# Hybrid layer: sparse attention, state-space heads and squared-ReLU MLP

A Trainium2 kernel in Tile, and a series of changes to it. Each change is traced through the code, then its result is given.

The kernel runs one layer for 256 tokens of width 2048. `operands` streams weights by DMA into `raw` and splits them into an F32R pair `hi` and `lo` inside a `w2` tile; `product` and `product_t` accumulate three partial products per contraction block in PSUM. Generators started by `spawn` and advanced by `step` place the attention, index, convolution and state-space work between those matmuls, with the tensor engine kept in program order. The MLP runs as `up` and `down`, and `add` folds each result into the residual `xr`. The framework derives the semaphores from the tiles' accesses, and tiles of one tag share a fixed number of slots.

## The inputs

The reference program's inputs, by name, type and shape:

~~~text
x: float32 [1, 256, 2048]
g_mix: float32 [1, 2048]
w_in: float32 [1, 2048, 5728]
conv_w: float32 [1, 4, 1536]
conv_b: float32 [1, 1536]
dt_bias: float32 [1, 16]
a_log: float32 [1, 16]
d_skip: float32 [1, 16]
g_ssd: float32 [1, 1024]
g_q: float32 [1, 128]
g_k: float32 [1, 128]
g_kidx: float32 [1, 64]
w_out: float32 [1, 2048, 2048]
g_mlp: float32 [1, 2048]
w_up: float32 [1, 2048, 8192]
w_down: float32 [1, 8192, 2048]
~~~

## The kernel

This version passes the check below.

~~~python
from contextlib import ExitStack
import numpy as np
import concourse.bass as bass
import concourse.tile as tile
from concourse import mybir
from concourse._compat import with_exitstack
F32 = mybir.dt.float32
F32R = mybir.dt.float32r
I32 = mybir.dt.int32
AF = mybir.ActivationFunctionType
OP = mybir.AluOpType
AX = mybir.AxisListType
P = 128
D = 2048
T = 256
NB = T // P
KT = D // P
DFF = 8192
EPS = 1e-6
NEG = -3.0e38
TAKEN = -3.4e38
MASKED = -1.0e30
TOPK = 64
HP = 600
WARM = 9
WB = 5
RB = 4
SPARE = 64
SHIFT = 16
RUN = 4
STRIDE = 16
Z0, XBC0, DT0, Q0, K0, V0, QI0, KI0, WI0, END = (
    0, 1024, 2560, 2576, 3600, 4112, 4624, 5648, 5712, 5728)
M0W = 304
IN_BLOCKS = [
    ("k", [(K0, V0)]),
    ("m0", [(KI0, END), (DT0, Q0), (V0, V0 + 208)]),
    ("qi", [(QI0, KI0)]),
    ("xbc", [(XBC0, DT0)]),
    ("m1", [(V0 + 208, QI0)]),
    ("q0", [(Q0, Q0 + 512)]),
    ("q1", [(Q0 + 512, K0)]),
    ("z0", [(Z0, Z0 + 512)]),
    ("z1", [(Z0 + 512, XBC0)]),
]
PAIRED = ("qi", "xbc")
VC = {}
_at = 0
for _n, _w in (("g_mix", 16), ("conv_w", 48), ("conv_b", 12), ("g_ssd", 8), ("g_mlp", 16), ("g_q", 1), ("g_k", 1), ("g_ki", 1)):
    VC[_n] = _at
    _at += _w
NVC = _at
VR = {}
_at = 0
for _n, _w in (("dt_bias", 16), ("a_log", 16), ("d_skip", 16)):
    VR[_n] = _at
    _at += _w
NVR = _at
@with_exitstack
def hymba_kernel(ctx: ExitStack, tc: tile.TileContext, xn, xt, w_in, w_out, w_up, w_down, vcol, vrow, out):
    nc = tc.nc
    ctx.enter_context(tc.manual_schedule(engines={nc.tensor.engine}))
    keep = ctx.enter_context(tc.tile_pool(name="keep", bufs=1))
    wts = ctx.enter_context(tc.tile_pool(name="wts", bufs=1))
    small = ctx.enter_context(tc.tile_pool(name="small", bufs=2))
    ps = ctx.enter_context(tc.tile_pool(name="ps", bufs=4, space=bass.MemoryType.PSUM))
    mid_stack = ExitStack()
    mid = mid_stack.enter_context(tc.tile_pool(name="mid", bufs=1))
    u4 = dict(tag="u4", bufs=6)
    u2 = dict(tag="u2", bufs=6)
    Y = dict(k=20, q=8, cb=11, pv=3, gate0=10, gate1=7, res=3, rr=16, conv=9, sc=2, dec=3, y=3)
    tasks = []
    done = set()
    def advance(t):
        try:
            t[1] = next(t[0])
        except StopIteration:
            tasks.remove(t)
            done.add(t[2])
    def spawn(task, name):
        tasks.append([task, 0, name])
        advance(tasks[-1])
    def step():
        for t in list(tasks):
            if isinstance(t[1], int) and t[1] > 0:
                t[1] -= 1
            elif not isinstance(t[1], str) or t[1] in done:
                advance(t)
    def need(name):
        while name not in done:
            step()
    def vcp(name, i=0):
        return vc[:, VC[name] + i:VC[name] + i + 1]
    def operands(src, n, load=None, shift=0, parts=2):
        pitch = (n + 63) // 64 * 64
        with tc.high_priority(offset=HP):
            raw = wts.tile([P, parts, pitch], F32, name="raw", tag="raw", bufs=RB)
            both = wts.tile([P, 2 * parts * pitch + SPARE], F32R, name="w2", tag="w2", bufs=WB)
            hi, lo = (both[:, shift + i * parts * pitch:shift + (i + 1) * parts * pitch]
                      .rearrange("p (k c) -> p k c", k=parts)[:, :, :n] for i in range(2))
            src = src.rearrange("p (k c) -> p k c", k=parts)
            step = parts if load is None else 1
            for i in range(0, parts, step):
                s = slice(i, i + step)
                nc.sync.dma_start(raw[:, s, :n], src[:, s])
                if load is not None:
                    load()
                nc.scalar.copy(hi[:, s], raw[:, s, :n])
                nc.vector.tensor_tensor(lo[:, s], raw[:, s, :n], hi[:, s].bitcast(F32), op=OP.subtract)
        return hi, lo
    other = []
    def mp(name):
        other.append(name)
        return ps.tile([P, 512], F32, name=name, tag="mid")
    def accumulator():
        return ps.tile([P, 512], F32, name="acc", tag="acc")
    def walk(a):
        return a.rearrange("p (c k i) -> p k c i", k=STRIDE // RUN, i=RUN)
    def product(src, n, left, load=None, tail=None):
        acc = [accumulator(), accumulator()]
        last = KT if tail is None else KT - 4
        def part(kt, out, b, wh, wl):
            s = slice(b * P, (b + 1) * P)
            ah, al = left(kt)
            free = tail is not None
            if not free:
                out, wh, wl = walk(out), walk(wh), walk(wl)
            nc.tensor.matmul(out, ah[:, s], wh, start=(kt == 0), stop=False, skip_group_check=free)
            nc.tensor.matmul(out, al[:, s], wh, start=False, stop=False, skip_group_check=free)
            nc.tensor.matmul(out, ah[:, s], wl, start=False, stop=(kt == KT - 1), skip_group_check=free)
        kept = []
        halves = [slice(0, n // 2), slice(n // 2, n)]
        if tail is not None:
            acc.append(mp("acc_t"))
        for kt in range(KT):
            if kt % 2 == 0:
                hi, lo = operands(src[kt // 2], n, load, SHIFT if tail is None else SPARE - SHIFT)
            wh, wl = hi[:, kt % 2], lo[:, kt % 2]
            if tail is None:
                for b in range(NB):
                    part(kt, acc[b][:, :n], b, wh, wl)
            elif kt < last:
                for c in halves if kt else [slice(0, n)]:
                    part(kt, acc[0][:, c], 0, wh[:, c], wl[:, c])
                for i, c in enumerate(halves):
                    part(kt, acc[1 + i][:, c], 1, wh[:, c], wl[:, c])
            else:
                kept.append((kt, wh, wl))
            step()
        if tail is not None:
            for kt, wh, wl in kept:
                for c in halves:
                    part(kt, acc[0][:, c], 0, wh[:, c], wl[:, c])
            tail(0, slice(0, n), acc[0])
            for i, c in enumerate(halves):
                for kt, wh, wl in kept:
                    part(kt, acc[1 + i][:, c], 1, wh[:, c], wl[:, c])
                tail(1, c, acc[1 + i][:, c])
        other.append("product")
        return acc
    def product_t(src, right):
        acc = accumulator().rearrange("p (c t) -> p c t", c=2)
        for i in range(4):
            hi, lo = operands(src[i], 1024, shift=SHIFT, parts=1)
            c = i % 2
            for k in range(8):
                kt = 8 * (i // 2) + k
                x = right(kt)
                s = slice(k * P, (k + 1) * P)
                todo = [(hi, 0, 0, T), (lo, 0, 0, T), (hi, 0, T, T)]
                if other:
                    other.clear()
                    todo[:1] = [(hi, 0, 0, P), (hi, P, P, T - P)]
                for j, (w, at, fr, n) in enumerate(todo):
                    nc.tensor.matmul(acc[:, c, at:at + n], w[:, 0, s], x[:, fr:fr + n], start=(i + k + j == 0),
                                     stop=(i >= 2 and k == 7 and j == len(todo) - 1), skip_group_check=True)
                if k % 4 == 3:
                    step()
        return acc
    ones = keep.tile([P, P], F32, name="ones")
    nc.gpsimd.memset(ones, 1.0)
    warm = small.tile([P, 1], F32, name="warm")
    nc.scalar.activation(warm, ones[:, :1], AF.Exp)
    pt = ps.tile([P, 512], F32, name="ps_w", tag="mid")
    for i in range(WARM):
        nc.tensor.matmul(pt[:, :P], ones, ones, start=True, stop=True)
    vc = keep.tile([P, NVC], F32, name="vc")
    keep.tile([P, 48], F32, name="gap0")
    hx = keep.tile([P, KT, 2 * T], F32R, name="hx")
    keep.tile([P, 16], F32, name="gap1")
    room = keep.tile([P, 4096], F32, name="room", tag="xr")
    x_done = []
    n_done = []
    ss1 = keep.tile([P, NB, 4], F32, name="ss1")
    def load_x():
        kt = len(x_done)
        xT = mid.tile([P, T], F32, name="xT", **u4)
        x_done.append(xT)
        nc.sync.dma_start(xT, xt[:, kt, :])
        if kt == 0:
            nc.scalar.dma_start(vc, vcol)
        nc.scalar.activation(hx[:, kt, :T], xT, AF.Copy, scale=vcp("g_mix", kt))
        nc.vector.scalar_tensor_tensor(hx[:, kt, T:], xT, vcp("g_mix", kt), hx[:, kt, :T].bitcast(F32),
                                       op0=OP.mult, op1=OP.subtract)
    def load_n():
        n_done.append(None)
        if len(n_done) % 2 == 0 and len(n_done) <= 8:
            j = len(n_done) // 2 - 1
            t = mid.tile([P, NB, 512], F32, name="xrow", **u4)
            nc.sync.dma_start(t, xn[:, :, 512 * j:512 * j + 512])
            for b in range(NB):
                nc.scalar.activation(t[:, b, :], t[:, b, :], AF.Square, accum_out=ss1[:, b, j:j + 1])
    def h_left(kt):
        return hx[:, kt, :T], hx[:, kt, T:]
    in_off = {}
    off = 0
    for name, cols in IN_BLOCKS:
        n = sum(b - a for a, b in cols)
        in_off[name] = (off, n)
        off += n * D
    def in_block(name, load=None):
        o, n = in_off[name]
        src = w_in[o:o + n * D].rearrange("(g p c) -> g p c", g=8, p=P)
        return product(src, n, h_left, load)
    def in_pair(name, i):
        o = in_off[name][0] + i * 256 * D
        return product_t(w_in[o:o + 256 * D].rearrange("(h p c) -> h p c", h=4, p=P), lambda kt: hx[:, kt, :])
    first_of_all = tc.high_priority()
    first_of_all.__enter__()
    jp = keep.tile([P, P], I32, name="jp")
    nc.gpsimd.iota(jp, pattern=[[1, P]], base=0, channel_multiplier=-1)
    ident = keep.tile([P, P], F32, name="ident")
    nc.vector.tensor_scalar(ident, jp, 0.0, None, op0=OP.is_equal)
    le = keep.tile([P, P], F32, name="le")
    nc.vector.tensor_scalar(le, jp, 0.0, None, op0=OP.is_ge)
    gt = keep.tile([P, P], F32, name="gt")
    nc.vector.tensor_scalar(gt, jp, 0.0, None, op0=OP.is_lt)
    gtr = keep.tile([P, P], F32R, name="gtr")
    nc.vector.tensor_copy(gtr, gt)
    neg = keep.tile([P, T], F32, name="neg")
    nc.vector.memset(neg[:, :P], 0.0)
    nc.vector.tensor_scalar(neg[:, P:], jp, 0.0, NEG, op0=OP.is_gt, op1=OP.mult)
    first_of_all.__exit__(None, None, None)
    def rsqrt(dst, src, scale, name, v=nc.vector):
        shape = list(src.shape)
        h = small.tile(shape, F32, name=f"rx_{name}", tag="rx")
        v.tensor_scalar(h, src, 0.5 * scale, 0.5 * EPS, op0=OP.mult, op1=OP.add)
        y = small.tile(shape, I32, name=f"ry_{name}", tag="ry")
        v.tensor_scalar(y, h.bitcast(I32), -0.5, float(0x5F3759DF - (1 << 22) - (1 << 31)), op0=OP.mult, op1=OP.add)
        yf = y.bitcast(F32)
        t = small.tile(shape, F32, name=f"rt_{name}", tag="rt")
        for it in range(3):
            v.tensor_tensor(t, yf, yf, op=OP.mult)
            v.tensor_tensor(t, t, h, op=OP.mult)
            v.tensor_scalar(t, t, 1.5, None, op0=OP.subtract)
            v.tensor_tensor(dst if it == 2 else yf, t, yf, op=OP.mult)
    rstd = keep.tile([P, NB], F32, name="rstd")
    rrow = mid.tile([P, T], F32, name="rrow")
    vr = keep.tile([P, 48], F32, name="vr")
    def stats():
        nc.sync.dma_start(vr, vrow)
        sst1 = small.tile([P, NB], F32, name="sst1", tag="sst1")
        nc.vector.tensor_reduce(out=sst1, in_=ss1, axis=AX.X, op=OP.add)
        rsqrt(rstd, sst1, 1.0 / D, "x", nc.vector)
        done.add("rstd")
        dg = mid.tile([P, NB, P], F32, name="dg", **u2)
        for b in range(NB):
            nc.vector.tensor_scalar(dg[:, b, :], ident, rstd[:, b:b + 1], None, op0=OP.mult)
        yield Y["rr"]
        pt = mp("ps_r")
        for b in range(NB):
            nc.tensor.matmul(pt[:, b * P:(b + 1) * P], ones, dg[:, b, :], start=True, stop=True)
        nc.scalar.copy(rrow, pt[:, :T])
    def evac(dst, src, b):
        nc.scalar.activation(dst, src, AF.Copy, scale=rstd[:, b:b + 1])
    xdt = room[:, :2048].rearrange("p (c x) -> p c x", c=NB)
    v = room[:, 2048:3072].rearrange("p (c x) -> p c x", c=NB)
    kT = room[:, 3072:].rearrange("p (h k) -> p h k", h=4)
    def transposes(src, n, name):
        pt = mp(f"pt_{name}")
        for i in range(n):
            nc.tensor.transpose(pt[:, i * P:(i + 1) * P], src[:, i * P:(i + 1) * P], ident)
        return pt
    def head_norm(acc, dst, gain, name):
        if name[0] != "k":
            yield "rstd"
        s4 = small.tile([P, NB, 4], F32, name="s4", tag="s4")
        r4 = small.tile([P, NB, 4], F32, name="r4", tag="r4")
        src = []
        for b in range(NB):
            t = mid.tile([P, 512], F32, name="qn", **u2)
            src.append(t)
            if name[0] == "k":
                nc.scalar.copy(t, acc[b])
            else:
                evac(t, acc[b], b)
            sq = mid.tile([P, 512], F32, name="sq", **u2)
            nc.scalar.activation(sq, t, AF.Square)
            nc.vector.tensor_reduce(out=s4[:, b, :], in_=sq.rearrange("p (h d) -> p h d", h=4), axis=AX.X, op=OP.add)
        if name[0] == "k":
            yield "rstd"
            for _ in range(2):
                nc.vector.tensor_tensor(s4, s4, rstd[:, :, None].to_broadcast([P, NB, 4]), op=OP.mult)
        rsqrt(r4, s4, 1.0 / P, name)
        if name[0] == "k":
            nc.vector.tensor_tensor(r4, r4, rstd[:, :, None].to_broadcast([P, NB, 4]), op=OP.mult)
        for b in range(NB):
            s3 = src[b].rearrange("p (h d) -> p h d", h=4)
            nc.vector.tensor_tensor(s3, s3, r4[:, b, :, None].to_broadcast([P, 4, P]), op=OP.mult)
        yield Y[name[0]]
        for b in range(NB):
            p = transposes(src[b], 4, name)
            nc.scalar.activation(dst[b], p.rearrange("p (h t) -> p h t", h=4), AF.Copy, scale=gain)
            yield 0
    sm = [mid.tile([P, 96], F32, name=f"sm{b}") for b in range(NB)]
    kss = keep.tile([P, NB], F32, name="kss")
    krs = keep.tile([P, NB], F32, name="krs")
    kih = mid.tile([P, T], F32R, name="kih")
    kil = mid.tile([P, 2, T], F32R, name="kil")
    qis = []
    wis = mid.tile([P, NB, 16], F32, name="wis")
    def index_keys():
        for b in range(NB):
            j = small.tile([P, 64], F32, name="kj", tag="kj")
            nc.scalar.activation(j, sm[b][:, :64], AF.Square, accum_out=kss[:, b:b + 1])
        rsqrt(krs, kss, 1.0 / 64, "ki")
        kd = []
        for b in range(NB):
            kd.append(mid.tile([P, 2, 64], F32, name=f"kd{b}", **u2))
            for r in range(2):
                nc.vector.tensor_scalar(kd[b][:, r, :], sm[b][:, :64], krs[:, b:b + 1], None, op0=OP.mult)
            nc.vector.tensor_scalar(wis[:, b, :], sm[b][:, 64:80], rstd[:, b:b + 1], 0.25, op0=OP.mult, op1=OP.mult)
        yield 7
        pt = mp("ps_ki")
        for b in range(NB):
            nc.tensor.transpose(pt[:, b * P:(b + 1) * P], kd[b].rearrange("p r d -> p (r d)"), ident)
        nc.vector.tensor_scalar(kih, pt[:, :T], vcp("g_ki"), None, op0=OP.mult)
        for i in range(2):
            s, o = slice(64 * i, 64 * i + 64), slice(64 - 64 * i, 128 - 64 * i)
            nc.vector.scalar_tensor_tensor(kil[s, i, :], pt[s, :T], vcp("g_ki")[s], kih[s].bitcast(F32),
                                           op0=OP.mult, op1=OP.subtract)
            nc.gpsimd.memset(kil[o, i, :].bitcast(F32), 0.0)
    def index_queries(acc):
        st = mid.tile([P, 4, T], F32R, name="qis", **u4)
        qis.append(st)
        s4 = st.rearrange("p (c r) t -> p c r t", r=2)
        for i in range(2):
            s, o = slice(64 * i, 64 * i + 64), slice(64 - 64 * i, 128 - 64 * i)
            nc.scalar.copy(s4[s, :, i, :], acc[s])
            nc.vector.tensor_tensor(s4[o, :, i, :], acc[s], s4[s, :, i, :].bitcast(F32), op=OP.subtract)
    def row(n, w=16):
        return vr[:, VR[n]:VR[n] + w]
    dt = mid.tile([P, NB, 16], F32, name="dt")
    adt = mid.tile([P, NB, 16], F32, name="adt")
    adh = mid.tile([P, NB, 16], F32R, name="adh")
    adl = mid.tile([P, NB, 16], F32R, name="adl")
    dst_ = mid.tile([P, 16], F32, name="dstate")
    eac = mid.tile([P, 16], F32, name="eac")
    def rates():
        ea = mid.tile([P, 16], F32, name="ea")
        nc.scalar.activation(ea, row("a_log"), AF.Exp)
        e = mid.tile([P, NB, 16], F32, name="sp_e")
        for b in range(NB):
            nc.vector.tensor_tensor(dt[:, b, :], sm[b][:, 80:96], row("dt_bias"), op=OP.add)
        na = mid.tile([P, NB, 16], F32, name="sp_a")
        nc.vector.scalar_tensor_tensor(na, dt, -1.0, dt, op0=OP.mult, op1=OP.max)
        nc.scalar.activation(e, na, AF.Exp, scale=-1.0)
        s = mid.tile([P, NB, 16], F32, name="sp_s")
        nc.vector.tensor_scalar(s, e, 2.0, None, op0=OP.add)
        nc.vector.reciprocal(s, s)
        nc.vector.tensor_tensor(s, s, e, op=OP.mult)
        u = mid.tile([P, NB, 16], F32, name="sp_u")
        nc.vector.tensor_tensor(u, s, s, op=OP.mult)
        pl = mid.tile([P, NB, 16], F32, name="sp_p")
        nc.vector.tensor_scalar(pl, u, 1.0 / 17, None, op0=OP.mult)
        for k in (15, 13, 11, 9, 7, 5, 3):
            nc.vector.scalar_tensor_tensor(pl, pl, 1.0 / k, u, op0=OP.add, op1=OP.mult)
        nc.vector.scalar_tensor_tensor(pl, pl, 1.0, s, op0=OP.add, op1=OP.mult)
        nc.vector.tensor_scalar(dt, dt, 0.0, None, op0=OP.max)
        nc.vector.scalar_tensor_tensor(dt, pl, 2.0, dt, op0=OP.mult, op1=OP.add)
        for b in range(NB):
            nc.vector.scalar_tensor_tensor(adt[:, b, :], dt[:, b, :], -1.0, ea, op0=OP.mult, op1=OP.mult)
        nc.vector.tensor_copy(adh, adt)
        nc.vector.tensor_tensor(adl, adt, adh.bitcast(F32), op=OP.subtract)
        yield 12
        pt = mp("ps_cs")
        nc.tensor.matmul(pt[:, :16], gt, adt[:, 0, :], start=True, stop=True)
        nc.tensor.matmul(pt[:, 16:32], le, adt[:, 1, :], start=True, stop=True)
        nc.scalar.activation(dst_, pt[:, :16], AF.Exp)
        nc.scalar.activation(eac, pt[:, 16:32], AF.Exp)
    amask = mid.tile([P, NB, T], F32, name="amask")
    def choose(b):
        nk = (b + 1) * P
        sc = mid.tile([P, T], F32, name=f"sc{b}", tag="sc", bufs=2)
        first = True
        for g in range(4):
            pts = [mp(f"ps_s{b}").rearrange("p (r k) -> p r k", r=2) for _ in range(2)]
            for i in range(4):
                q = qis[g][:, i, b * P:(b + 1) * P]
                nc.tensor.matmul(pts[i // 2][:, i % 2, :], q, kih, start=True, stop=False)
                nc.tensor.matmul(pts[i // 2][:, i % 2, :], q, kil[:, i % 2, :], start=False, stop=True)
            for r in range(2):
                rl = mid.tile([P, 2, T], F32, name="rl", **u2)
                nc.scalar.activation(rl[:, :, :nk], pts[r][:, :, :nk], AF.Relu, scale=0.125)
                for i in range(2):
                    h = 4 * g + 2 * r + i
                    nc.vector.scalar_tensor_tensor(sc[:, :nk], rl[:, i, :nk], wis[:, b, h:h + 1],
                                                   neg[:, T - nk:] if first else sc[:, :nk],
                                                   op0=OP.mult, op1=OP.add)
                    first = False
            yield Y["sc"]
        done.add(f"scores{b}")
        for it in range(TOPK // 8):
            m8 = small.tile([P, 8], F32, name="m8", tag="m8")
            nc.vector.max(m8, sc[:, :nk])
            nc.vector.match_replace(out=sc[:, :nk], in_to_replace=m8, in_values=sc[:, :nk], imm_value=TAKEN)
            yield 1
        nc.vector.tensor_scalar(sc[:, :nk], sc[:, :nk], TAKEN, MASKED, op0=OP.is_gt, op1=OP.mult)
        nc.vector.tensor_tensor(amask[:, b, :nk], sc[:, :nk], neg[:, T - nk:], op=OP.add)
    def index():
        yield "index_keys"
        yield 5
        yield from choose(0)
        yield from choose(1)
    xs = mid.tile([P, NB, 1024], F32, name="xs")
    bc = mid.tile([P, 4, T], F32, name="bc")
    hd = lambda t: t.rearrange("p (h d) -> p h d", d=64)
    def conv(acc, i):
        pad = mid.tile([P, 2, T + 3], F32, name="pad", tag="pad", bufs=2)
        nc.gpsimd.memset(pad[:, :, :3], 0.0)
        nc.vector.tensor_tensor(pad[:, :, 3:], acc, rrow[:, None, :].to_broadcast([P, 2, T]), op=OP.mult)
        o = mid.tile([P, 2, T], F32, name="xc", **u2) if i < 4 else bc[:, 2 * (i - 4):2 * (i - 4) + 2, :]
        for j in range(2):
            ct = 2 * i + j
            nc.scalar.activation(o[:, j, :], pad[:, j, 0:T], AF.Copy, scale=vcp("conv_w", ct))
            for k in range(1, 4):
                nc.vector.scalar_tensor_tensor(o[:, j, :], pad[:, j, k:k + T], vcp("conv_w", 12 * k + ct), o[:, j, :],
                                               op0=OP.mult, op1=OP.add)
            nc.scalar.activation(o[:, j, :], o[:, j, :], AF.Silu, bias=vcp("conv_b", ct))
        if i < 4:
            yield Y["conv"]
            pt = mp("ps_xs")
            for c in range(NB):
                for j in range(2):
                    nc.tensor.transpose(pt[:, (2 * c + j) * P:(2 * c + j + 1) * P], o[:, j, c * P:(c + 1) * P], ident)
            x4 = pt.rearrange("p (c h d) -> p c h d", c=NB, d=64)
            for dst, f in ((xs, row("d_skip")[:, None, 4 * i:4 * i + 4, None]), (xdt, dt[:, :, 4 * i:4 * i + 4, None])):
                nc.vector.tensor_tensor(dst[:, :, 256 * i:256 * i + 256].rearrange("p c (h d) -> p c h d", d=64), x4,
                                        f.to_broadcast([P, NB, 4, 64]), op=OP.mult)
    xdd = [None]
    bn = mid.tile([P, T], F32, name="bn")
    cbm = mid.tile([P, NB, 2, P], F32, name="cbm")
    def inputs():
        yield "conv3"
        xdd[0] = mid.tile([P, 1024], F32, name="xdd", **u4)
        nc.vector.tensor_tensor(hd(xdd[0]), hd(xdt[:, 0, :]), dst_[:, :, None].to_broadcast([P, 16, 64]), op=OP.mult)
    def states():
        yield "conv5"
        yield "inputs"
        yield Y["cb"]
        for c in range(NB):
            pt = mp("ps_cb")
            for g in range(2):
                s_ = slice(c * P, (c + 1) * P)
                nc.tensor.matmul(pt[:, g * P:(g + 1) * P], bc[:, g, s_], bc[:, 2 + g, s_], start=True, stop=True)
            nc.vector.tensor_tensor(cbm[:, c], pt[:, :T].rearrange("p (g l) -> p g l", g=2),
                                    le[:, None, :].to_broadcast([P, 2, P]), op=OP.mult)
        pt = mp("ps_bn")
        for g in range(2):
            nc.tensor.transpose(pt[:, g * P:(g + 1) * P], bc[:, g, :P], ident)
        nc.scalar.copy(bn, pt[:, :T])
        yield 6
        state = mid.tile([P, 1024], F32, name="state", **u4)
        xdd.append(state)
        for g in range(2):
            pt = mp("ps_st")
            nc.tensor.matmul(pt, bn[:, g * P:(g + 1) * P], xdd[0][:, 512 * g:512 * g + 512], start=True, stop=True)
            nc.scalar.copy(state[:, 512 * g:512 * g + 512], pt)
            yield 0
    def ssd(c, g):
        m = []
        for q in range(2):
            h0 = 8 * g + 4 * q
            vvs = []
            for a in (adh, adl):
                vvs.append(mid.tile([P, 4, P], F32R, name="vv", tag="vv", bufs=4))
                nc.gpsimd.tensor_tensor(vvs[-1], le[:, None, :].to_broadcast([P, 4, P]),
                                        a[:, c, h0:h0 + 4].bitcast(F32)[:, :, None].to_broadcast([P, 4, P]), op=OP.mult)
            yield Y["dec"]
            pt = mp("ps_dec")
            for i in range(2):
                nc.tensor.matmul(pt, gtr, vvs[i], start=(i == 0), stop=(i == 1))
            mt = mid.tile([P, 4, P], F32, name="mt", **u2)
            nc.scalar.activation(mt, pt.rearrange("p (h l) -> p h l", h=4), AF.Exp)
            nc.vector.tensor_tensor(mt, mt, cbm[:, c, g, None, :].to_broadcast([P, 4, P]), op=OP.mult)
            m.append(mt)
        yield Y["y"]
        pt = mp("ps_y")
        for i in range(8):
            h = 8 * g + i
            nc.tensor.matmul(pt[:, 64 * i:64 * i + 64], m[i // 4][:, i % 4, :], xdt[:, c, 64 * h:64 * h + 64],
                             start=True, stop=True)
        half = xs[:, c, 512 * g:512 * g + 512]
        nc.vector.tensor_tensor(half, half, pt, op=OP.add)
        if c == 1:
            pt = mp("ps_yo")
            nc.tensor.matmul(pt, bc[:, 2 + g, P:], xdd[1][:, 512 * g:512 * g + 512], start=True, stop=True)
            t = mid.tile([P, 512], F32, name="yo", **u2)
            nc.vector.tensor_tensor(hd(t), hd(pt), eac[:, 8 * g:8 * g + 8, None].to_broadcast([P, 8, 64]), op=OP.mult)
            nc.vector.tensor_tensor(half, half, t, op=OP.add)
        yield 0
    def ssd_all():
        yield "states"
        yield 2
        for g in range(2):
            for c in range(NB):
                yield from ssd(c, g)
            done.add(f"ssd{g}")
    yah = mid.tile([P, 8, T], F32R, name="yah")
    yal = mid.tile([P, 8, T], F32R, name="yal")
    def split(hi, lo, k0, b, pt):
        p3 = pt.rearrange("p (k t) -> p k t", k=4)
        s = slice(b * P, (b + 1) * P)
        nc.scalar.copy(hi[:, k0:k0 + 4, s], p3)
        nc.vector.tensor_tensor(lo[:, k0:k0 + 4, s], p3, hi[:, k0:k0 + 4, s].bitcast(F32), op=OP.subtract)
    def attend(hp, b, qT):
        nk = (b + 1) * P
        L = mid.tile([P, 4, T], F32, name=f"L{b}", **u4)
        mx = small.tile([P, 4], F32, name="mx", tag="mx")
        sm4 = small.tile([P, 4], F32, name="sm4", tag="sm4")
        for r in range(2):
            pt = mp(f"ps_l{b}").rearrange("p (r k) -> p r k", r=2)
            for i in range(2):
                nc.tensor.matmul(pt[:, i, :nk], qT[:, 2 * r + i, :], kT[:, 2 * hp + r, :nk], start=True, stop=True)
            nc.vector.scalar_tensor_tensor(L[:, 2 * r:2 * r + 2, :nk], pt[:, :, :nk], float(P) ** -0.5,
                                           amask[:, b, None, :nk].to_broadcast([P, 2, nk]),
                                           op0=OP.mult, op1=OP.add)
        nc.vector.tensor_reduce(out=mx, in_=L[:, :, :nk], axis=AX.X, op=OP.max)
        nc.vector.tensor_scalar(mx, mx, -1.0, None, op0=OP.mult)
        for h in range(4):
            nc.scalar.activation(L[:, h, :nk], L[:, h, :nk], AF.Exp, bias=mx[:, h:h + 1],
                                 accum_out=sm4[:, h:h + 1])
        nc.vector.reciprocal(sm4, sm4)
        nc.vector.tensor_tensor(L[:, :, :nk], L[:, :, :nk], sm4[:, :, None].to_broadcast([P, 4, nk]), op=OP.mult)
        yield 7
        pT = []
        for kb in range(b + 1):
            t = mid.tile([P, 512], F32, name=f"pT{b}{kb}", **u2)
            pt = mp(f"ps_pt{b}")
            for i in range(4):
                nc.tensor.transpose(pt[:, i * P:(i + 1) * P], L[:, i, kb * P:(kb + 1) * P], ident)
            nc.scalar.copy(t, pt)
            pT.append(t)
        yield Y["pv"]
        pt = mp(f"ps_o{b}")
        for r in range(2):
            hk = 2 * hp + r
            for kb in range(b + 1):
                nc.tensor.matmul(pt[:, r * T:(r + 1) * T], v[:, kb, hk * P:(hk + 1) * P],
                                 pT[kb][:, r * T:(r + 1) * T], start=(kb == 0), stop=(kb == b))
        split(yah, yal, 4 * hp, b, pt)
    def attention(hp, acc):
        q = [mid.tile([P, 4, P], F32, name=f"qT{hp}{b}", tag="qT", bufs=3) for b in range(NB)]
        yield from head_norm(acc, q, vcp("g_q"), f"q{hp}")
        yield "k"
        yield "index"
        yield 2
        for b in (1, 0):
            spawn(attend(hp, b, q[b]), f"att{hp}{b}")
            yield 3
    def split_rows(rows, hi, lo, k0, gain):
        for k in range(0, 4, 2):
            pt = mp("ps_sr").rearrange("p (k t) -> p k t", k=2)
            for i in range(2):
                for b in range(NB):
                    nc.tensor.transpose(pt[:, i, b * P:(b + 1) * P], rows[b][:, (k + i) * P:(k + i + 1) * P], ident)
            for i in range(2):
                kt = k0 + k + i
                nc.scalar.activation(hi[:, kt, :], pt[:, i, :], AF.Copy, scale=gain(kt))
                nc.vector.scalar_tensor_tensor(lo[:, kt, :], pt[:, i, :], gain(kt), hi[:, kt, :].bitcast(F32),
                                               op0=OP.mult, op1=OP.subtract)
            yield 0
    ys = {}
    def gate(g, acc):
        s2 = small.tile([P, NB], F32, name="s2", tag="s2")
        r2 = small.tile([P, NB], F32, name="r2", tag="r2")
        zs = []
        for b in range(NB):
            zs.append(mid.tile([P, 512], F32, name="zs", **u2))
            nc.scalar.activation(zs[b], acc[b], AF.Silu, scale=rstd[:, b:b + 1])
        yield f"ssd{g}"
        rows = [xs[:, b, 512 * g:512 * g + 512] for b in range(NB)]
        for b in range(NB):
            nc.vector.tensor_tensor(rows[b], rows[b], zs[b], op=OP.mult)
            j = mid.tile([P, 512], F32, name="zj", **u2)
            nc.scalar.activation(j, rows[b], AF.Square, accum_out=s2[:, b:b + 1])
        rsqrt(r2, s2, 1.0 / 512, f"z{g}", nc.vector)
        hi = mid.tile([P, 4, T], F32R, name="ysh", **u4)
        lo = mid.tile([P, 4, T], F32R, name="ysl", **u4)
        ys[g] = hi, lo
        for b in range(NB):
            nc.scalar.activation(rows[b], rows[b], AF.Copy, scale=r2[:, b:b + 1])
        yield Y[f"gate{g}"]
        yield from split_rows(rows, hi, lo, 0, lambda kt: vcp("g_ssd", 4 * g + kt))
    xr = []
    x2x = []
    def run():
        acc = in_block("k", load_x)
        spawn(head_norm(acc, [kT[:, :, b * P:(b + 1) * P] for b in range(NB)], vcp("g_k"), "k"), "k")
        acc = in_block("m0", load_n)
        spawn(stats(), "stats")
        for b in range(NB):
            evac(sm[b], acc[b][:, :96], b)
            evac(v[:, b, :208], acc[b][:, 96:M0W], b)
        spawn(index_keys(), "index_keys")
        spawn(rates(), "rates")
        for i in range(4):
            index_queries(in_pair("qi", i))
        spawn(index(), "index")
        need("stats")
        for i in range(6):
            spawn(conv(in_pair("xbc", i), i), f"conv{i}")
            if i == 3:
                spawn(inputs(), "inputs")
        spawn(states(), "states")
        acc = in_block("m1")
        for b in range(NB):
            evac(v[:, b, 208:], acc[b][:, :M0W], b)
        spawn(ssd_all(), "ssd")
        spawn(attention(0, in_block("q0")), "att0")
        spawn(attention(1, in_block("q1")), "att1")
        spawn(gate(0, in_block("z0")), "gate0")
        spawn(gate(1, in_block("z1")), "gate1")
        for hp in range(2):
            for b in range(NB):
                need(f"att{hp}")
                need(f"att{hp}{b}")
        xr = keep.tile([P, NB, D], F32, name="xr", tag="xr")
        for j in range(4):
            nc.sync.dma_start(xr[:, :, 512 * j:512 * j + 512], xn[:, :, 512 * j:512 * j + 512])
        def y_left(kt):
            if kt < 8:
                return yah[:, kt, :], yal[:, kt, :]
            need(f"gate{kt // 4 - 2}")
            hi, lo = ys[kt // 4 - 2]
            return hi[:, kt % 4, :], lo[:, kt % 4, :]
        ss2 = keep.tile([P, NB, 4], F32, name="ss2")
        box = []
        def residual(j, acc):
            rows = [xr[:, b, 512 * j:512 * j + 512] for b in range(NB)]
            for b in range(NB):
                nc.vector.tensor_tensor(rows[b], rows[b], acc[b], op=OP.add)
            yield Y["res"] if j < 3 else 1
            if not box:
                box.append(keep.tile([P, KT, 2 * T], F32R, name="x2x", tag="hx"))
            yield from split_rows(rows, box[0][:, :, :T], box[0][:, :, T:], 4 * j, lambda kt: vcp("g_mlp", kt))
            for b in range(NB):
                junk = mid.tile([P, 512], F32, name="junk2", **u2)
                nc.scalar.activation(junk, rows[b], AF.Square, accum_out=ss2[:, b, j:j + 1])
        for j in range(4):
            spawn(residual(j, product(w_out[j], 512, y_left)), f"res{j}")
        return xr, box, ss2
    xr, box, ss2 = run()
    def x2(kt):
        if kt >= KT - 4:
            need("res3")
        return box[0][:, kt, :]
    first = product_t(w_up[0], x2)
    while tasks:
        step()
    sst = keep.tile([P, NB], F32, name="sst")
    rs2 = keep.tile([P, NB], F32, name="rs2")
    rs4 = keep.tile([P, NB], F32, name="rs4")
    nc.vector.tensor_reduce(out=sst, in_=ss2, axis=AX.X, op=OP.add)
    rsqrt(rs2, sst, 1.0 / D, "x2")
    nc.vector.tensor_tensor(rs4, rs2, rs2, op=OP.mult)
    mid_stack.close()
    mlp = ctx.enter_context(tc.tile_pool(name="mlp", bufs=2))
    def up(q):
        uh = mlp.tile([P, KT, T], F32R, name="uh")
        ul = mlp.tile([P, KT, T], F32R, name="ul")
        for j in range(8):
            r = mlp.tile([P, 2, T], F32, name="r")
            acc = first if q + j == 0 else product_t(w_up[8 * q + j], x2)
            nc.scalar.activation(r, acc, AF.Relu)
            nc.vector.tensor_tensor(r, r, acc, op=OP.mult)
            s = slice(2 * j, 2 * j + 2)
            nc.scalar.copy(uh[:, s, :], r)
            nc.vector.tensor_tensor(ul[:, s, :], r, uh[:, s, :].bitcast(F32), op=OP.subtract)
        return uh, ul
    def down(q, u):
        for j in range(4):
            def add(b, c, acc):
                c = slice(512 * j + c.start, 512 * j + c.stop)
                nc.vector.scalar_tensor_tensor(xr[:, b, c], acc, rs4[:, b:b + 1], xr[:, b, c], op0=OP.mult, op1=OP.add)
                if q == 3:
                    nc.sync.dma_start(out[b * P:(b + 1) * P, c], xr[:, b, c])
            end = q == 3 and j == 3
            acc = product(w_down[4 * q + j], 512, lambda kt: (u[0][:, kt, :], u[1][:, kt, :]), tail=add if end else None)
            for b in range(0 if end else NB):
                add(b, slice(0, 512), acc[b])
    u = [up(0)]
    for q in range(1, 4):
        u.append(up(q))
        down(q - 1, u[q - 1])
    down(3, u[3])
def _tiles(w, n):
    m = w.shape[1] // n
    return np.ascontiguousarray(w.reshape(8, 2, P, m, n).transpose(3, 0, 2, 1, 4)).reshape(m, 8, P, 2 * n)
def _pairs(w):
    m = w.shape[1] // 256
    return np.ascontiguousarray(w.reshape(2, 8, P, m, 2, P).transpose(3, 0, 4, 2, 1, 5)).reshape(m, 4, P, 1024)
def kernel(x, g_mix, w_in, conv_w, conv_b, dt_bias, a_log, d_skip, g_ssd, g_q, g_k, g_kidx, w_out, g_mlp,
           w_up, w_down):
    import concourse.bacc as bacc
    from concourse.bass_utils import run_bass_kernel_spmd as run
    a = {k: np.asarray(v) for k, v in locals().items() if k in _NAMES}
    x2 = a["x"].reshape(T, D)
    wi = a["w_in"][0]
    wo = a["w_out"][0]
    order = np.r_[1024:2048, 0:1024]
    wd = a["w_down"][0]
    arrays = {
        "xn": np.ascontiguousarray(x2.reshape(NB, P, D).transpose(1, 0, 2)),
        "xt": np.ascontiguousarray(x2.T.reshape(KT, P, T).transpose(1, 0, 2)),
        "w_in": np.concatenate([
            (_pairs(wi[:, cols[0][0]:cols[0][1]]) if name in PAIRED else
             _tiles(np.concatenate([wi[:, s:e] for s, e in cols], axis=1), sum(e - s for s, e in cols))).ravel()
            for name, cols in IN_BLOCKS]),
        "w_out": _tiles(wo[order], 512),
        "w_up": _pairs(a["w_up"][0]),
        "w_down": np.concatenate([_tiles(wd[q * D:(q + 1) * D], 512) for q in range(4)]),
        "vcol": np.ascontiguousarray(np.concatenate([
            a["g_mix"][0].reshape(16, P), a["conv_w"][0].reshape(48, P), a["conv_b"][0].reshape(12, P),
            a["g_ssd"][0].reshape(8, P), a["g_mlp"][0].reshape(16, P), a["g_q"], a["g_k"], np.concatenate([a["g_kidx"], a["g_kidx"]], axis=1)]).T),
        "vrow": np.ascontiguousarray(np.broadcast_to(np.concatenate([
            a["dt_bias"][0], a["a_log"][0], a["d_skip"][0]]), (P, NVR))),
    }
    nc = bacc.Bacc("TRN2", target_bir_lowering=False, num_devices=1)
    args = {k: nc.dram_tensor(f"in_{k}", v.shape, F32, kind="ExternalInput").ap() for k, v in arrays.items()}
    out = nc.dram_tensor("out_y", (T, D), F32, kind="ExternalOutput").ap()
    with tile.TileContext(nc) as tc:
        hymba_kernel(tc, out=out, **args)
    r = run(nc, [{f"in_{k}": v for k, v in arrays.items()}], core_ids=[0])
    return r.results[0]["out_y"].reshape(1, T, D)
_NAMES = ("x", "g_mix", "w_in", "conv_w", "conv_b", "dt_bias", "a_log", "d_skip", "g_ssd", "g_q", "g_k", "g_kidx",
          "w_out", "g_mlp", "w_up", "w_down")
~~~

## The check

Each version is built for the chip and then run in the instruction-level simulator with its race detector on. The run must end, and the outputs must be finite and agree with the reference within bounds. A version can fail by a data race (a PSUM bank conflict among them), a semaphore race, a deadlock, NaN or inf, wrong values, a read of memory that it has not written, or a refusal by the build. The simulator fills memory that was never written with NaN and refuses most reads of bytes that still belong to an earlier tile. Tile gives a tile its slot at its first write; tiles of one tag take their slots in the order in which the code first writes them, while other ready work may be reordered; a deadlock over slots is found when the kernel is built.

## Change 1, to the kernel above

~~~diff
--- before.py
+++ after.py
@@ -26,9 +26,11 @@
 WB = 5
 RB = 4
 SPARE = 64
-SHIFT = 16
-RUN = 4
-STRIDE = 16
+SHIFT_T = 16
+WEAVES = [None, ("m", 2, 2), ("o", 2, 2), ("om", 2, 2),
+          None, ("m", 32, 2), ("o", 32, 2), ("om", 32, 2),
+          None, ("m", 2, 16), ("o", 2, 16), ("om", 2, 16),
+          ("m", 128, 2), ("om", 128, 2), ("m", 8, 8), None]
 Z0, XBC0, DT0, Q0, K0, V0, QI0, KI0, WI0, END = (
     0, 1024, 2560, 2576, 3600, 4112, 4624, 5648, 5712, 5728)
 M0W = 304
@@ -91,22 +93,19 @@
             step()
     def vcp(name, i=0):
         return vc[:, VC[name] + i:VC[name] + i + 1]
-    def operands(src, n, load=None, shift=0, parts=2):
-        pitch = (n + 63) // 64 * 64
+    def operands(src, n, load=None, shift=0):
         with tc.high_priority(offset=HP):
-            raw = wts.tile([P, parts, pitch], F32, name="raw", tag="raw", bufs=RB)
-            both = wts.tile([P, 2 * parts * pitch + SPARE], F32R, name="w2", tag="w2", bufs=WB)
-            hi, lo = (both[:, shift + i * parts * pitch:shift + (i + 1) * parts * pitch]
-                      .rearrange("p (k c) -> p k c", k=parts)[:, :, :n] for i in range(2))
-            src = src.rearrange("p (k c) -> p k c", k=parts)
-            step = parts if load is None else 1
-            for i in range(0, parts, step):
+            raw = wts.tile([P, n], F32, name="raw", tag="raw", bufs=RB)
+            both = wts.tile([P, 2 * n + SPARE], F32R, name="w2", tag="w2", bufs=WB)
+            hi, lo = both[:, shift:shift + n], both[:, shift + n:shift + 2 * n]
+            step = n if load is None else n // 2
+            for i in range(0, n, step):
                 s = slice(i, i + step)
-                nc.sync.dma_start(raw[:, s, :n], src[:, s])
+                nc.sync.dma_start(raw[:, s], src[:, s])
                 if load is not None:
                     load()
-                nc.scalar.copy(hi[:, s], raw[:, s, :n])
-                nc.vector.tensor_tensor(lo[:, s], raw[:, s, :n], hi[:, s].bitcast(F32), op=OP.subtract)
+                nc.scalar.copy(hi[:, s], raw[:, s])
+                nc.vector.tensor_tensor(lo[:, s], raw[:, s], hi[:, s].bitcast(F32), op=OP.subtract)
         return hi, lo
     other = []
     def mp(name):
@@ -114,17 +113,23 @@
         return ps.tile([P, 512], F32, name=name, tag="mid")
     def accumulator():
         return ps.tile([P, 512], F32, name="acc", tag="acc")
-    def walk(a):
-        return a.rearrange("p (c k i) -> p k c i", k=STRIDE // RUN, i=RUN)
-    def product(src, n, left, load=None, tail=None):
+    def woven(a, k, i):
+        return a.rearrange("p (k c i) -> p c k i", k=k, i=i)
+    def straight(a, k, i):
+        return a.rearrange("p (c k i) -> p c k i", k=k, i=i)
+    def product(src, n, left, load=None, tail=None, weave=None):
         acc = [accumulator(), accumulator()]
         last = KT if tail is None else KT - 4
         def part(kt, out, b, wh, wl):
             s = slice(b * P, (b + 1) * P)
             ah, al = left(kt)
             free = tail is not None
-            if not free:
-                out, wh, wl = walk(out), walk(wh), walk(wl)
+            if weave is not None:
+                where, k, i = weave
+                if "o" in where:
+                    out = woven(out, k, i)
+                if "m" in where:
+                    wh, wl = woven(wh, k, i), woven(wl, k, i)
             nc.tensor.matmul(out, ah[:, s], wh, start=(kt == 0), stop=False, skip_group_check=free)
             nc.tensor.matmul(out, al[:, s], wh, start=False, stop=False, skip_group_check=free)
             nc.tensor.matmul(out, ah[:, s], wl, start=False, stop=(kt == KT - 1), skip_group_check=free)
@@ -134,8 +139,9 @@
             acc.append(mp("acc_t"))
         for kt in range(KT):
             if kt % 2 == 0:
-                hi, lo = operands(src[kt // 2], n, load, SHIFT if tail is None else SPARE - SHIFT)
-            wh, wl = hi[:, kt % 2], lo[:, kt % 2]
+                hi, lo = operands(src[kt // 2], 2 * n, load, 0 if tail is None else SPARE - SHIFT_T)
+            w = slice(kt % 2 * n, kt % 2 * n + n)
+            wh, wl = hi[:, w], lo[:, w]
             if tail is None:
                 for b in range(NB):
                     part(kt, acc[b][:, :n], b, wh, wl)
@@ -161,7 +167,7 @@
     def product_t(src, right):
         acc = accumulator().rearrange("p (c t) -> p c t", c=2)
         for i in range(4):
-            hi, lo = operands(src[i], 1024, shift=SHIFT, parts=1)
+            hi, lo = operands(src[i], 1024, shift=SHIFT_T)
             c = i % 2
             for k in range(8):
                 kt = 8 * (i // 2) + k
@@ -172,7 +178,7 @@
                     other.clear()
                     todo[:1] = [(hi, 0, 0, P), (hi, P, P, T - P)]
                 for j, (w, at, fr, n) in enumerate(todo):
-                    nc.tensor.matmul(acc[:, c, at:at + n], w[:, 0, s], x[:, fr:fr + n], start=(i + k + j == 0),
+                    nc.tensor.matmul(acc[:, c, at:at + n], w[:, s], x[:, fr:fr + n], start=(i + k + j == 0),
                                      stop=(i >= 2 and k == 7 and j == len(todo) - 1), skip_group_check=True)
                 if k % 4 == 3:
                     step()
@@ -690,13 +696,19 @@
         return uh, ul
     def down(q, u):
         for j in range(4):
+            weave = WEAVES[4 * q + j]
             def add(b, c, acc):
                 c = slice(512 * j + c.start, 512 * j + c.stop)
-                nc.vector.scalar_tensor_tensor(xr[:, b, c], acc, rs4[:, b:b + 1], xr[:, b, c], op0=OP.mult, op1=OP.add)
+                to = xr[:, b, c]
+                if weave is not None and weave[0] != "om":
+                    acc = (woven if weave[0] == "o" else straight)(acc, *weave[1:])
+                    to = (woven if weave[0] == "m" else straight)(to, *weave[1:])
+                nc.vector.scalar_tensor_tensor(to, acc, rs4[:, b:b + 1], to, op0=OP.mult, op1=OP.add)
                 if q == 3:
                     nc.sync.dma_start(out[b * P:(b + 1) * P, c], xr[:, b, c])
             end = q == 3 and j == 3
-            acc = product(w_down[4 * q + j], 512, lambda kt: (u[0][:, kt, :], u[1][:, kt, :]), tail=add if end else None)
+            acc = product(w_down[4 * q + j], 512, lambda kt: (u[0][:, kt, :], u[1][:, kt, :]), tail=add if end else None,
+                          weave=weave)
             for b in range(0 if end else NB):
                 add(b, slice(0, 512), acc[b])
     u = [up(0)]
~~~

The change packs `raw` and `w2` flat without `pitch`, drops `walk`, and lets `WEAVES` reorder the matmul views in `down`, with `add` undoing the order. Two things are to be checked: whether the `to` and `acc` views in `add` pair matching columns in patterns `scalar_tensor_tensor` can encode, and whether `hi` and `lo` stay inside `w2` and select each `kt`'s weights.

`down` for `q = 0`, `j = 1` takes `("m", 2, 2)`. `part` reads the weights through `woven` and leaves `out` plain, so PSUM column 4c + 2k + i holds weight column 256k + 2c + i. `add` views `acc` through `straight` and `to` through `woven`, both indexed (c, k, i), so the columns match.

The shapes decide. `straight(acc, 2, 2)` has steps 4, 2, 1 over 128, 2, 2 elements and merges into one run of 512. `woven(to, 2, 2)` has steps 2, 256, 1 over the same counts: a run of two ends at 2, not 256, and two steps of 256 make 512, not 2, so no pair merges. `to` is output and second tensor of `scalar_tensor_tensor`, whose encoding has room for two free dimensions, the most that any other use in the kernel gives it (`attend`); here there are three. `("o", 2, 2)` at `j = 2` puts three on `acc`, but is met later.

`hi` and `lo` hold: in `product`, `w2` has 4n + 64 elements, `lo` ends at 4n, or 4n + 48 with a tail, and `w` picks the half of `kt % 2`. The build stops at the first woven `add`.

Verdict: the build refuses it.

Result: the version was refused by the build.

~~~text
AssertionError: scalar_tensor_tensor: in1 lowers to [[4096, 128], [2, 128], [256, 2], [1, 2]], which has 3 free dimensions of more than one element; the compiler back end takes at most two besides the partition dimension (contiguous dimensions merge: slice or rearrange the operand so that they do, or issue one scalar_tensor_tensor per outer index) (the compiler back end: "ScalarTensorTensor instruction requires 2D or 3D inputs")
  line 755, in kernel: hymba_kernel(tc, out=out, **args)
  line 717, in hymba_kernel: down(q - 1, u[q - 1])
  line 713, in down: add(b, slice(0, 512), acc[b])
  line 706, in add: nc.vector.scalar_tensor_tensor(to, acc, rs4[:, b:b + 1], to, op0=OP.mult, op1=OP.add)
~~~

## Change 2, to the kernel above

~~~diff
--- before.py
+++ after.py
@@ -26,9 +26,7 @@
 WB = 5
 RB = 4
 SPARE = 64
-SHIFT = 16
-RUN = 4
-STRIDE = 16
+SHIFT_T = 16
 Z0, XBC0, DT0, Q0, K0, V0, QI0, KI0, WI0, END = (
     0, 1024, 2560, 2576, 3600, 4112, 4624, 5648, 5712, 5728)
 M0W = 304
@@ -91,22 +89,19 @@
             step()
     def vcp(name, i=0):
         return vc[:, VC[name] + i:VC[name] + i + 1]
-    def operands(src, n, load=None, shift=0, parts=2):
-        pitch = (n + 63) // 64 * 64
+    def operands(src, n, load=None, shift=0):
         with tc.high_priority(offset=HP):
-            raw = wts.tile([P, parts, pitch], F32, name="raw", tag="raw", bufs=RB)
-            both = wts.tile([P, 2 * parts * pitch + SPARE], F32R, name="w2", tag="w2", bufs=WB)
-            hi, lo = (both[:, shift + i * parts * pitch:shift + (i + 1) * parts * pitch]
-                      .rearrange("p (k c) -> p k c", k=parts)[:, :, :n] for i in range(2))
-            src = src.rearrange("p (k c) -> p k c", k=parts)
-            step = parts if load is None else 1
-            for i in range(0, parts, step):
+            raw = wts.tile([P, n], F32, name="raw", tag="raw", bufs=RB)
+            both = wts.tile([P, 2 * n + SPARE], F32R, name="w2", tag="w2", bufs=WB)
+            hi, lo = both[:, shift:shift + n], both[:, shift + n:shift + 2 * n]
+            step = n if load is None else n // 2
+            for i in range(0, n, step):
                 s = slice(i, i + step)
-                nc.sync.dma_start(raw[:, s, :n], src[:, s])
+                nc.sync.dma_start(raw[:, s], src[:, s])
                 if load is not None:
                     load()
-                nc.scalar.copy(hi[:, s], raw[:, s, :n])
-                nc.vector.tensor_tensor(lo[:, s], raw[:, s, :n], hi[:, s].bitcast(F32), op=OP.subtract)
+                nc.scalar.copy(hi[:, s], raw[:, s])
+                nc.vector.tensor_tensor(lo[:, s], raw[:, s], hi[:, s].bitcast(F32), op=OP.subtract)
         return hi, lo
     other = []
     def mp(name):
@@ -114,8 +109,6 @@
         return ps.tile([P, 512], F32, name=name, tag="mid")
     def accumulator():
         return ps.tile([P, 512], F32, name="acc", tag="acc")
-    def walk(a):
-        return a.rearrange("p (c k i) -> p k c i", k=STRIDE // RUN, i=RUN)
     def product(src, n, left, load=None, tail=None):
         acc = [accumulator(), accumulator()]
         last = KT if tail is None else KT - 4
@@ -123,8 +116,6 @@
             s = slice(b * P, (b + 1) * P)
             ah, al = left(kt)
             free = tail is not None
-            if not free:
-                out, wh, wl = walk(out), walk(wh), walk(wl)
             nc.tensor.matmul(out, ah[:, s], wh, start=(kt == 0), stop=False, skip_group_check=free)
             nc.tensor.matmul(out, al[:, s], wh, start=False, stop=False, skip_group_check=free)
             nc.tensor.matmul(out, ah[:, s], wl, start=False, stop=(kt == KT - 1), skip_group_check=free)
@@ -134,8 +125,9 @@
             acc.append(mp("acc_t"))
         for kt in range(KT):
             if kt % 2 == 0:
-                hi, lo = operands(src[kt // 2], n, load, SHIFT if tail is None else SPARE - SHIFT)
-            wh, wl = hi[:, kt % 2], lo[:, kt % 2]
+                hi, lo = operands(src[kt // 2], 2 * n, load, 0 if tail is None else SPARE - SHIFT_T)
+            w = slice(kt % 2 * n, kt % 2 * n + n)
+            wh, wl = hi[:, w], lo[:, w]
             if tail is None:
                 for b in range(NB):
                     part(kt, acc[b][:, :n], b, wh, wl)
@@ -161,7 +153,7 @@
     def product_t(src, right):
         acc = accumulator().rearrange("p (c t) -> p c t", c=2)
         for i in range(4):
-            hi, lo = operands(src[i], 1024, shift=SHIFT, parts=1)
+            hi, lo = operands(src[i], 1024, shift=SHIFT_T)
             c = i % 2
             for k in range(8):
                 kt = 8 * (i // 2) + k
@@ -172,7 +164,7 @@
                     other.clear()
                     todo[:1] = [(hi, 0, 0, P), (hi, P, P, T - P)]
                 for j, (w, at, fr, n) in enumerate(todo):
-                    nc.tensor.matmul(acc[:, c, at:at + n], w[:, 0, s], x[:, fr:fr + n], start=(i + k + j == 0),
+                    nc.tensor.matmul(acc[:, c, at:at + n], w[:, s], x[:, fr:fr + n], start=(i + k + j == 0),
                                      stop=(i >= 2 and k == 7 and j == len(todo) - 1), skip_group_check=True)
                 if k % 4 == 3:
                     step()
~~~

The change stores `raw` and `w2` as flat rows without `pitch` padding, removes `walk`, and feeds the matmuls of `product` contiguous slices. Two things are to be checked: whether the slice `w` selects the columns of its own `kt` in both `hi` and `lo` at every block width, and whether each shifted `lo` ends inside the `w2` tile.

`_tiles` lays each row of `src[kt // 2]` out as n columns of the even `kt`, then n of the odd one. `operands(src[kt // 2], 2 * n, ...)` keeps those positions in `hi` and `lo`, so `w` takes [0, n) or [n, 2n), for n = 512 and for n = 304 alike. With `load`, `step = n // 2` is one such half: two DMAs fill the row and `load` runs twice per pair, 16 times in all, before `part` reads that pair. Without `walk`, `out`, `wh` and `wl` all run in plain column order, so column c accumulates into column c.

The tile has `2 * n + SPARE` elements, n being the width passed. At shift 0, `lo` ends at 2048 of 2112 for 512-wide blocks and at 1216 of 1280 for 304-wide ones. The tail's shift of 48 ends at 2096, and `product_t` with 16 ends at 2064, both of 2112. The Trainium skill's page "SBUF — State Buffer" asks that an operand start at a multiple of its element size, which whole fp32 offsets meet. The widest `w2` remains 2112 and the widest `raw` 1024 elements, so the slots need no more space.

Verdict: it passes the check.

Result: the version passed the check.

## Change 3, on top of change 2

~~~diff
--- before.py
+++ after.py
@@ -27,6 +27,10 @@
 RB = 4
 SPARE = 64
 SHIFT_T = 16
+WEAVES = [None, ("m", 2, 2), ("o", 2, 2), ("om", 2, 2),
+          None, ("m", 32, 2), ("o", 32, 2), ("om", 32, 2),
+          None, ("m", 2, 16), ("o", 2, 16), ("om", 2, 16),
+          ("m", 128, 2), ("om", 128, 2), ("m", 8, 8), None]
 Z0, XBC0, DT0, Q0, K0, V0, QI0, KI0, WI0, END = (
     0, 1024, 2560, 2576, 3600, 4112, 4624, 5648, 5712, 5728)
 M0W = 304
@@ -109,13 +113,23 @@
         return ps.tile([P, 512], F32, name=name, tag="mid")
     def accumulator():
         return ps.tile([P, 512], F32, name="acc", tag="acc")
-    def product(src, n, left, load=None, tail=None):
+    def woven(a, k, i):
+        return a.rearrange("p (k c i) -> p c k i", k=k, i=i)
+    def straight(a, k, i):
+        return a.rearrange("p (c k i) -> p c k i", k=k, i=i)
+    def product(src, n, left, load=None, tail=None, weave=None):
         acc = [accumulator(), accumulator()]
         last = KT if tail is None else KT - 4
         def part(kt, out, b, wh, wl):
             s = slice(b * P, (b + 1) * P)
             ah, al = left(kt)
             free = tail is not None
+            if weave is not None:
+                where, k, i = weave
+                if "o" in where:
+                    out = woven(out, k, i)
+                if "m" in where:
+                    wh, wl = woven(wh, k, i), woven(wl, k, i)
             nc.tensor.matmul(out, ah[:, s], wh, start=(kt == 0), stop=False, skip_group_check=free)
             nc.tensor.matmul(out, al[:, s], wh, start=False, stop=False, skip_group_check=free)
             nc.tensor.matmul(out, ah[:, s], wl, start=False, stop=(kt == KT - 1), skip_group_check=free)
@@ -186,9 +200,12 @@
     ss1 = keep.tile([P, NB, 4], F32, name="ss1")
     def load_x():
         kt = len(x_done)
-        xT = mid.tile([P, T], F32, name="xT", **u4)
-        x_done.append(xT)
-        nc.sync.dma_start(xT, xt[:, kt, :])
+        if kt % 2 == 0:
+            x_done.append(mid.tile([P, 2, T], F32, name="xT", **u4))
+            nc.sync.dma_start(x_done[-1], xt[:, kt:kt + 2, :])
+        else:
+            x_done.append(x_done[-1])
+        xT = x_done[-1][:, kt % 2, :]
         if kt == 0:
             nc.scalar.dma_start(vc, vcol)
         nc.scalar.activation(hx[:, kt, :T], xT, AF.Copy, scale=vcp("g_mix", kt))
@@ -682,13 +699,25 @@
         return uh, ul
     def down(q, u):
         for j in range(4):
+            weave = WEAVES[4 * q + j]
             def add(b, c, acc):
                 c = slice(512 * j + c.start, 512 * j + c.stop)
-                nc.vector.scalar_tensor_tensor(xr[:, b, c], acc, rs4[:, b:b + 1], xr[:, b, c], op0=OP.mult, op1=OP.add)
+                to = xr[:, b, c]
+                pieces = [(to, acc)]
+                if weave is not None and weave[0] != "om":
+                    where, k, i = weave
+                    acc = (woven if where == "o" else straight)(acc, k, i)
+                    to = (woven if where == "m" else straight)(to, k, i)
+                    n = 512 // (k * i)
+                    pieces = ([(to[:, m], acc[:, m]) for m in range(n)] if n < k else
+                              [(to[:, :, m], acc[:, :, m]) for m in range(k)])
+                for t, a in pieces:
+                    nc.vector.scalar_tensor_tensor(t, a, rs4[:, b:b + 1], t, op0=OP.mult, op1=OP.add)
                 if q == 3:
                     nc.sync.dma_start(out[b * P:(b + 1) * P, c], xr[:, b, c])
             end = q == 3 and j == 3
-            acc = product(w_down[4 * q + j], 512, lambda kt: (u[0][:, kt, :], u[1][:, kt, :]), tail=add if end else None)
+            acc = product(w_down[4 * q + j], 512, lambda kt: (u[0][:, kt, :], u[1][:, kt, :]), tail=add if end else None,
+                          weave=weave)
             for b in range(0 if end else NB):
                 add(b, slice(0, 512), acc[b])
     u = [up(0)]
~~~

The change adds `WEAVES` reorderings to the matmuls of `down`, splits the update in `add` into `pieces`, and loads two `xT` blocks per DMA. Two things are to be checked: whether `pieces` cover every column of `xr` once with the matching `acc` column, and whether `load_x` gives each `kt` its own half of a tile that still holds its slot.

Under `"m"`, the plain PSUM column (c, k, i) holds weight column (k, c, i); `add` reads `acc` through `straight` and `to` through `woven`, both as (c, k, i). Under `"o"` the views swap; under `"om"` output and weights permute alike and the plain pair stands. `n` counts c: for (32, 2) and (128, 2) it is 8 and 2, below k, and `to[:, m]` visits every c. For (2, 2), (2, 16) and (8, 8), `to[:, :, m]` visits every k. Each set covers 512 columns once, in pieces of at most two free dimensions, as in `attend`. The matmul views keep unit-step inner runs of 2, 8 or 16 and three free dimensions, the form that `walk` gave the matmuls of the kernel above with runs of 4.

`load_x` runs 16 times. An even `kt` appends a `[P, 2, T]` tile filled from `xt[:, kt:kt + 2, :]`; an odd one appends that tile again, so `len(x_done)` still counts calls and `kt % 2` picks the half. Eight 2 KiB tiles share six `u4` slots, whose size `xrow` sets at 4 KiB. The seventh tile waits for the first one's four readers, all earlier in the code and waiting on nothing later.

Verdict: it passes the check.

Result: the version passed the check.
